# A change to a kernel

A Trainium2 kernel in Tile for eight cores. Each change is traced through the code before it is run; then its result is given, and at the end why.

## The inputs

From the reference program:

~~~python
D_MODEL = 2048
BATCH = 1
SEQ = 256
DEPTH = 1
PLE_DIM = 256
EPS = 1e-6
GM_CHUNK = 128
GM_GROUP_DIM = 128
GM_GROUPS = D_MODEL // 256
GM_WIDTH = GM_GROUPS * GM_GROUP_DIM
DN_HEAD_DIM = 128
DN_HEADS = D_MODEL // DN_HEAD_DIM
DN_WIDTH = DN_HEADS * DN_HEAD_DIM
DN_CONV = 4
DN_CHUNK = 64
D_FF = ((-(-(8 * D_MODEL) // 3) + 255) // 256) * 256
IN_SIZES = (2 * GM_WIDTH, 3 * DN_WIDTH, DN_WIDTH, DN_HEADS, DN_HEADS, 2 * D_MODEL)
IN_WIDTH = sum(IN_SIZES)
IN_SPLIT_POINTS = tuple(int(c) for c in np.cumsum(IN_SIZES)[:-1])
kernel_name = "hybrid_gmlp_gated_deltanet_block"
~~~

The reference program's inputs, by name, type and shape, before any split over the cores:

~~~text
x: bfloat16 [1, 256, 2048]
p: bfloat16 [1, 1, 256, 256]
norm_mix: bfloat16 [1, 2048]
w_in: bfloat16 [1, 2048, 14368]
gm_v_norm: bfloat16 [1, 1024]
gm_w_s: bfloat16 [1, 8, 128, 128]
gm_b_s: bfloat16 [1, 8, 128]
dn_conv_w: bfloat16 [1, 4, 6144]
dn_a_log: bfloat16 [1, 16]
dn_dt_bias: bfloat16 [1, 16]
dn_out_norm: bfloat16 [1, 128]
w_branch_a: bfloat16 [1, 1024, 2048]
w_branch_b: bfloat16 [1, 2048, 2048]
w_out: bfloat16 [1, 2048, 2048]
norm_ffn: bfloat16 [1, 2048]
w_gate_up: bfloat16 [1, 2048, 11264]
w_down: bfloat16 [1, 5632, 2048]
ple_norm: bfloat16 [1, 2048]
w_ple_gate: bfloat16 [1, 2048, 2048]
w_ple_proj: bfloat16 [1, 256, 2048]
norm_final: bfloat16 [2048]
~~~

## The kernel

This version passes the check below. Parts that the changes do not touch are left out, as marked.

~~~python
import numpy as np
import ml_dtypes
from concourse import mybir
import concourse.bass as bass
F16 = mybir.dt.float16
F32 = mybir.dt.float32
BF = mybir.dt.bfloat16
ACT = mybir.ActivationFunctionType
ALU = mybir.AluOpType
EPS = 1e-6
ALL = ("core_a", "core_b", "hbm")
GROUPS = [list(range(8))]
DFF = 5632
FC = DFF // 8
def input_shard_spec():
    return {
        "gm_v_norm": (None, ALL),
        "gm_w_s": (None, ALL, None, None),
        "gm_b_s": (None, ALL, None),
        "dn_a_log": (None, ALL),
        "dn_dt_bias": (None, ALL),
        "w_branch_a": (None, None, ALL),
# ... lines 23 to 31 left out
def _constants():
    j = np.arange(128)[:, None]
    i = np.arange(128)[None, :]
    same = (j // 64) == (i // 64)
    f32 = [np.eye(128), (same & (j <= i)), same]
    f16 = [same & (j <= i), same & (i < j)]
    for b in (1, 2, 4, 8, 16, 32):
        blk = (j // (2 * b)) == (i // (2 * b))
        low = blk & (j % (2 * b) >= b) & (i % (2 * b) < b)
        f16.append(-1.0 * low)
    c32 = np.concatenate([np.asarray(t, np.float32) for t in f32], axis=1)
    c16 = np.concatenate([np.asarray(t, np.float16) for t in f16], axis=1)
    return np.ascontiguousarray(c32), np.ascontiguousarray(c16)
def kernel(tc, ins, outs):
    nc = tc.nc
    out = outs[0]
    pid = nc.partition_id()
    vpid = pid
    V, S, G, T = nc.vector, nc.scalar, nc.gpsimd, nc.tensor
# ... lines 51 to 55 left out
    with es:
        P = es.enter_context(tc.sbuf_pool(name="main", bufs=1))
        W2 = es.enter_context(tc.sbuf_pool(name="work2", bufs=2))
        MM = es.enter_context(tc.psum_pool(name="mm", bufs=2))
        DN = es.enter_context(tc.psum_pool(name="dn", bufs=5))
        TP = es.enter_context(tc.psum_pool(name="tp", bufs=1))
        WR = es.enter_context(tc.sbuf_pool(name="ring", bufs=10))
# ... lines 63 to 65 left out
        PA = stage_a.__enter__()
        def ring(shape, dt, name):
            return WR.tile(shape, dt, name=name, tag="w")
        def x8(shape, dt, name):
            return X8.tile(shape, dt, name=name, tag="x")
        def y4(shape, dt, name):
            return Y4.tile(shape, dt, name=name, tag="y")
        def mm_ps(name):
            return MM.tile([128, 512], F32, name=name, tag="mm")
        def dn_ps(name, shape, dt=F32):
            return DN.tile(shape, dt, name=name, tag="dn")
        def tp_ps(name, shape, dt=F16):
            return TP.tile(shape, dt, name=name, tag="tp")
        w_in = ins["w_in"][0].rearrange("(k p) n -> p k n", p=128)
        x_d = ins["x"][0].rearrange("(t p) d -> p t d", p=128)
        nm = lambda a, r: a.rearrange("(r f) -> r f", f=128)
        prma = PA.tile([16, 128], BF, name="prma")
        nc.sync.dma_start(out=prma[:], in_=nm(ins["norm_mix"][0], 16))
        x_sb = x8([128, 2, 2048], BF, "x_sb")
# ... lines 85 to 87 left out
        prmc = PA.tile([24, 128], BF, name="prmc")
        prmb = PA.tile([6, 128], BF, name="prmb")
        bulk = []
        def load(dst, src, throttle=False):
            ins_ = nc.sync.dma_start(out=dst, in_=src)
            if throttle:
                tc.add_manual_dep(
                    ins_.ins, bulk[-3].ins.name,
                    mybir.DependencyInfo(mybir.DependencyClass.Sync, mybir.DependencyReason.DATA),
                    reason="bulk loads in flight",
                )
            bulk.append(ins_)
        def wcols(name, base, n, split=2, between=()):
            t = ring([128, 16, n], BF, name)
            step = 16 // split
            between = list(between)
            for k in range(0, 16, step):
                load(t[:, k : k + step, :], w_in[:, k : k + step, bass.ds(pid * n + base, n)])
                if between:
                    small(*between.pop(0))
            return t
        def small(dst, src):
            nc.sync.dma_start(out=dst, in_=src)
        cw = ins["dn_conv_w"][0].rearrange("j (s f) -> (j s) f", s=3)
        cw_h = [(prmc[h * 12 : h * 12 + 12, :], cw[:, bass.ds(pid * 256 + h * 128, 128)]) for h in range(2)]
        alog = PA.tile([128, 2], BF, name="alog")
        dtb = PA.tile([128, 2], BF, name="dtb")
        wk = wcols("wk", 4096, 256, 4, [*cw_h, (dtb[:], ins["dn_dt_bias"][0:1, :].to_broadcast([128, 2]))])
        wba = PA.tile([128, 16, 32], BF, name="wba")
        load(wba[:], w_in[:, :, 10240:10272])
        c32 = P.tile([128, 384], F32, name="c32")
        load(c32[:], c32_d[:])
        c16 = P.tile([128, 8 * 128], F16, name="c16")
        load(c16[:], c16_d[:])
        wq = wcols("wq", 2048, 256, 2, [(alog[:], ins["dn_a_log"][0:1, :].to_broadcast([128, 2])), (prmb[0:2, :], nm(ins["norm_ffn"][0], 2))])
        wv = wcols("wv", 6144, 256, 2, [(prmb[2:4, :], nm(ins["ple_norm"][0], 2)), (prmb[4:5, :], nm(ins["gm_v_norm"][0], 1))])
        small(prmb[5:6, :], nm(ins["dn_out_norm"][0], 1))
        wz = wcols("wz", 8192, 256)
        wgm = ring([128, 16, 256], BF, "wgm")
        for base, o in ((1024, 0), (0, 128)):
            for k in (0, 8):
                load(wgm[:, k : k + 8, o : o + 128], w_in[:, k : k + 8, bass.ds(pid * 128 + base, 128)])
        ws_sb = PA.tile([128, 128], BF, name="ws_sb")
        small(ws_sb[:], ins["gm_w_s"][0, 0])
        bs_bc = PA.tile([128, 128], BF, name="bs_bc")
        small(bs_bc[:], ins["gm_b_s"][0].to_broadcast([128, 128]))
# ... lines 134 to 147 left out
        FCH = [(0, 256), (256, 256), (512, 192)]
        wgu = {}
        for f0, fn, kn in ((0, 256, 8), (256, 448, 4)):
            for k in range(0, 16, kn):
# ... lines 152 to 159 left out
                for kk in range(kn):
                    if f0 == 0:
                        wgu[0, k + kk] = t_[:, kk]
                    else:
                        wgu[1, k + kk] = t_[:, kk, :, 0:256]
                        wgu[2, k + kk] = t_[:, kk, :, 256:448]
            if f0 == 0:
                x_own = P.tile([128, 2, 256], BF, name="x_own")
                load(x_own[:], x_d[:, :, bass.ds(pid * 256, 256)])
                pT_in = P.tile([128, 2, 256], BF, name="p_sb")
                load(pT_in[:], ins["p"][0, 0].rearrange("(t p) d -> p t d", p=128))
                wpp = P.tile([128, 2, 256], BF, name="w_pp")
                load(wpp[:], ins["w_ple_proj"][0].rearrange("(k p) n -> p k n", p=128))
                gfin = P.tile([128, 256], BF, name="gfin")
                load(gfin[:], ins["norm_final"][:].unsqueeze(0).to_broadcast([128, 256]))
        I32 = c32[:, 0:128]
        U32 = c32[:, 128:256]
        B32 = c32[:, 256:384]
        m_incl = c16[:, 0:128]
        m_strict = c16[:, 128:256]
        m_lvl = [c16[:, 256 + 128 * l : 384 + 128 * l] for l in range(6)]
        warm = tp_ps("warm", [128, 512], F32)
        wsrc = P.tile([128, 512], BF, name="wsrc")
        V.memset(wsrc[:], 1.0)
        for _ in range(9):
            T.matmul(warm[:], lhsT=wsrc[:, 0:128], rhs=wsrc[:], start=True, stop=True)
        from concourse.masks import make_identity
        idb = P.tile([128, 128], BF, name="idb")
        make_identity(nc, idb[:])
        idh = P.tile([128, 128], F16, name="idh")
        idh_op = V.tensor_copy(idh[:], idb[:])
        onesb = P.tile([128, 128], BF, name="onesb")
        V.memset(onesb[:], 1.0)
        mhalf = P.tile([128, 16], F32, name="mhalf")
        V.memset(mhalf[:], -0.5)
        ones32 = P.tile([128, 16], F32, name="ones32")
        V.memset(ones32[:], 1.0)
        r2048 = P.tile([128, 4], F32, name="r2048")
        V.memset(r2048[:], 1.0 / 2048)
        tl0 = P.tile([128, 1], F32, name="tl0")
        S.activation(tl0[:], mhalf[:, 0:1], ACT.Softplus)
        def bc(ap, n):
            return ap.to_broadcast([128, n])
        def rstd(ss, n, d, name, scale=1.0):
            t = W2.tile([128, n], F32, name="rs_t", tag=f"rs_t{n}")
            q = 1.0 / (scale * scale)
            V.tensor_scalar(out=t[:], in0=ss, scalar1=q / d, scalar2=q * EPS, op0=ALU.mult, op1=ALU.add)
            r = P.tile([128, n], F32, name=name)
            G.tensor_tensor(out=r[:], in0=t[:], in1=mhalf[:, :n], op=ALU.pow)
            return r
        vn = PA.tile([128, 2, 4, 128], F16, name="vn")
        V.memset(vn[:], 0.0)
        qdz = PA.tile([128, 2, 2, 2, 128], F16, name="qdz")
        V.memset(qdz[:], 0.0)
        g_mix = P.tile([128, 16], F32, name="g_mix")
        ppa = dn_ps("ppa", [128, 16], BF)
        T.transpose(ppa[:], prma[:], idb[0:16, 0:16])
        gm_op = V.tensor_copy(g_mix[:], ppa[:])
        for _ in range(4):
            T.matmul(warm[:], lhsT=wsrc[:, 0:128], rhs=wsrc[:], start=True, stop=True)
        act6 = PA.tile([128, 6, 256], F16, name="act6")
        xj = act6[:].rearrange("p a b -> p (a b)").bitcast(BF)
        hT = x8([128, 16, 256], F16, "hT")
        def after(inst, other, reason="activation table groups"):
            tc.add_manual_dep(
                inst.ins, other.ins.name,
                mybir.DependencyInfo(mybir.DependencyClass.NoSync, mybir.DependencyReason.DATA),
                reason=reason,
            )
        dg = [PA.tile([128, 128], F16, name=f"dg{t}") for t in range(2)]
        def sq_act(t, a, b, acc):
            return S.activation(xj[:, 0 : b - a], x_sb[:, t, a:b], ACT.Square, accum_out=acc)
        def sq_dve(t, a, b, acc):
            return V.scalar_tensor_tensor(
                out=xj[:, 512 : 512 + b - a], in0=x_sb[:, t, a:b], scalar=1.0, in1=x_sb[:, t, a:b],
                op0=ALU.mult, op1=ALU.mult, accum_out=acc,
            )
        xss = [W2.tile([128, 4], F32, name="xss", tag="xss") for t in range(2)]
        for t in range(2):
            for c in range(2):
                sq_act(t, c * 1024, c * 1024 + 512, xss[t][:, 2 * c : 2 * c + 1])
                last_sq = sq_dve(t, c * 1024 + 512, c * 1024 + 1024, xss[t][:, 2 * c + 1 : 2 * c + 2])
                if t == 0 and c == 1:
                    after(last_sq, idh_op, "identity early")
            st = W2.tile([128, 1], F32, name="xst", tag="xst")
            xjk = W2.tile([128, 4], F32, name="xjk", tag="xjk")
            xj_op = V.scalar_tensor_tensor(
                out=xjk[:], in0=xss[t][:], scalar=EPS * 512, in1=r2048[:, 0:4], op0=ALU.add, op1=ALU.mult, accum_out=st[:],
            )
            r = P.tile([128, 1], F32, name=f"xr{t}")
            G.tensor_tensor(out=r[:], in0=st[:], in1=mhalf[:, :1], op=ALU.pow)
            if t == 1:
                after(xj_op, dg_op, "first half first")
            if t == 0:
                after(xj_op, gm_op, "gains early")
            dg_op = V.tensor_scalar(out=dg[t][:], in0=idh[:], scalar1=r[:, 0:1], scalar2=None, op0=ALU.mult)
        for t in range(2):
            for q in range(4):
                ps = dn_ps("xT", [128, 4, 128])
                for k in range(4):
                    kk = q * 4 + k
                    T.matmul(ps[:, k, :], lhsT=x_sb[:, t, kk * 128 : kk * 128 + 128], rhs=dg[t][:], start=True, stop=True)
                if q == 1 or (t == 1 and q == 3):
                    for k in range(4):
                        kk = q * 4 + k
                        S.activation(hT[:, kk, t * 128 : (t + 1) * 128], ps[:, k, :], ACT.Copy, scale=g_mix[:, kk : kk + 1])
                else:
                    V.tensor_tensor(
                        out=hT[:, q * 4 : q * 4 + 4, t * 128 : (t + 1) * 128], in0=ps[:],
                        in1=g_mix[:, q * 4 : q * 4 + 4].unsqueeze(2).to_broadcast([128, 4, 128]), op=ALU.mult,
                    )
        def proj_fm(w, c0, n=256):
            ps = mm_ps("pfm")
            for k in range(16):
                T.matmul(ps[:, :n], lhsT=w[:, k, c0 : c0 + 128], rhs=hT[:, k, :], start=(k == 0), stop=(k == 15))
            return ps
        run = {}
        def open_run(dsts, n):
            run["with"] = tc.collective(replica_groups=GROUPS, shared_outs=dsts, sems=n)
            run["cc"] = run["with"].__enter__()
            run["sems"] = list(run["cc"].sems)
        def close_run():
            run["with"].__exit__(None, None, None)
        def allgather(dst, src, pattern, **how):
            sem = run["sems"].pop(0)
            inc = run["cc"].remote_dma_broadcast_einops(dst, src, remote_sem=sem, **(how or {"repeat": pattern}))
            run["cc"].wait_inc(sem, inc, acquire=[dst])
        def alltoall(dst, src, pattern):
            allgather(dst, src, None, rearrange=pattern)
        ya_all = y4([128, 8, 256], F16, "ya_all")
        yb_all = [y4([128, 8, 2, 128], F16, f"yb_all{t}") for t in range(2)]
        vss_all = P.tile([128, 8, 2], F32, name="vss_all")
# ... lines 292 to 295 left out
        x1s_all = [P.tile([128, 8, 1], F32, name=f"x1s_all{t}") for t in range(2)]
# ... lines 297 to 300 left out
        cwb = P.tile([128, 24], BF, name="cwb")
# ... lines 302 to 304 left out
        prmT = P.tile([128, 30], F32, name="prmT")
        ppb = tp_ps("ppb", [128, 6], BF)
        T.transpose(ppb[:], prmb[:], idb[0:6, 0:6])
        V.tensor_copy(prmT[:, 24:30], ppb[:])
        g_gmv = prmT[:, 28:29]
        g_dno = P.tile([128, 1], F32, name="g_dno")
        V.tensor_scalar(out=g_dno[:], in0=prmT[:, 29:30], scalar1=0.5, scalar2=None, op0=ALU.mult)
        diag = PA.tile([128, 24, 128], BF, name="diag")
        pre = PA.tile([128, 6, 260], F16, name="pre")
        V.memset(pre[:, :, 0:3], 0.0)
        sq = PA.tile([128, 4, 256], BF, name="sq")
        def conv_diag(sidx):
            dv = diag[:].rearrange("p (g s) f -> p s g f", s=3)[:, sidx]
            cv = cwb[:].rearrange("p (g s) -> p s g", s=3)[:, sidx]
            (G if sidx == 2 else V).tensor_tensor(
                out=dv, in0=idb[:].unsqueeze(1).to_broadcast([128, 8, 128]), in1=cv.unsqueeze(2).to_broadcast([128, 8, 128]), op=ALU.mult
            )
        def conv_in(sidx, h, w):
            ti = sidx * 2 + h
            ps = proj_fm(w, h * 128)
            S.copy(pre[:, ti, 3:259], ps[:, :256])
        def conv(sidx, h):
            ti = sidx * 2 + h
            pc = mm_ps("pconv")[:, :256]
            for j in range(4):
                T.matmul(
                    pc, lhsT=diag[:, h * 12 + j * 3 + sidx, :], rhs=pre[:, ti, j : j + 256],
                    start=(j == 0), stop=(j == 3),
                )
            th = W2.tile([128, 256], F32, name="cth", tag="cth")
            after(S.activation(th[:], pc, ACT.Tanh, scale=0.5), first_sp)
            V.scalar_tensor_tensor(out=act6[:, ti, :], in0=th[:], scalar=1.0, in1=pc, op0=ALU.add, op1=ALU.mult)
            if sidx < 2:
                V.tensor_tensor(out=sq[:, ti, :], in0=act6[:, ti, :], in1=act6[:, ti, :], op=ALU.mult)
        pba = dn_ps("pba", [128, 2, 32])
        for t in range(2):
            for k in range(16):
                T.matmul(
                    pba[:, t, :], lhsT=hT[:, k, t * 128 : (t + 1) * 128], rhs=wba[:, k, :],
                    start=(k == 0), stop=(k == 15),
                )
        sm = lambda name: PA.tile([128, 2, 2], F32, name=name)
        zz, bb, gg = sm("zz"), sm("bb"), sm("gg")
        V.tensor_tensor(
            out=zz[:], in0=pba[:, :, bass.ds(vpid * 2 + 16, 2)], in1=dtb[:].unsqueeze(1).to_broadcast([128, 2, 2]), op=ALU.add
        )
        first_sp = S.activation(zz[:], zz[:], ACT.Softplus)
        V.tensor_copy(bb[:], pba[:, :, bass.ds(vpid * 2, 2)])
        ea = PA.tile([128, 2], F32, name="ea")
        after(S.activation(ea[:], alog[:], ACT.Exp), first_sp)
        V.scalar_tensor_tensor(
            out=gg[:], in0=zz[:], scalar=-1.0, in1=ea[:].unsqueeze(1).to_broadcast([128, 2, 2]),
            op0=ALU.mult, op1=ALU.mult,
        )
        conv_diag(1)
        conv_in(1, 0, wk)
        conv_in(1, 1, wk)
        growp = dn_ps("growp", [128, 4, 128])
        pg = dn_ps("pg", [128, 8])
        ggf = gg[:].rearrange("p t h -> p (t h)")
        g3 = PA.tile([128, 3, 4], BF, name="g3")
        gr = PA.tile([128, 4], F32, name="gr")
        V.tensor_copy(g3[:, 0, :], ggf)
        V.tensor_tensor(out=gr[:], in0=ggf, in1=g3[:, 0, :], op=ALU.subtract)
        V.tensor_copy(g3[:, 1, :], gr[:])
        V.tensor_tensor(out=g3[:, 2, :], in0=gr[:], in1=g3[:, 1, :], op=ALU.subtract)
# ... lines 371 to 375 left out
        gcs = PA.tile([128, 8], F32, name="gcs")
        V.tensor_copy(gcs[:], pg[:])
        dec = PA.tile([128, 4, 128], F32, name="dec")
# ... lines 379 to 383 left out
        beta = PA.tile([128, 4], F32, name="beta")
        V.tensor_scalar(out=beta[:], in0=tb[:].rearrange("p t h -> p (t h)"), scalar1=1.0, scalar2=0.5, op0=ALU.add, op1=ALU.mult)
        bhalf = PA.tile([128, 4], F32, name="bhalf")
        V.tensor_scalar(out=bhalf[:], in0=beta[:], scalar1=0.5, scalar2=None, op0=ALU.mult)
        def l2(s):
            pn = dn_ps("pn", [128, 2, 2])
            for t in range(2):
                for h in range(2):
                    T.matmul(pn[:, t, h : h + 1], lhsT=sq[:, 2 * s + h, t * 128 : (t + 1) * 128], rhs=onesb[:, 0:1], start=True, stop=True)
            nt = PA.tile([128, 4], F32, name=f"nt{s}")
            scale = 128.0 if s == 0 else 1.0
            V.tensor_scalar(out=nt[:], in0=pn[:].rearrange("p t h -> p (t h)"), scalar1=4.0 * EPS, scalar2=scale, op0=ALU.add, op1=ALU.mult)
            return nt
        conv(1, 0)
        conv(1, 1)
        kbg = PA.tile([128, 4, 128], F16, name="kbg")
        ktl = PA.tile([128, 4, 128], F16, name="ktl")
        vb = PA.tile([128, 4, 128], F16, name="vb")
        M = PA.tile([128, 4, 128], F16, name="M")
        Y = PA.tile([128, 4, 128], F16, name="Y")
        Ml = [PA.tile([128, 4, 128], F16, name=f"Ml{l}") for l in range(5)]
        qkT = PA.tile([128, 4, 128], F16, name="qkT")
        X = [PA.tile([128, 4, 128], F16, name=f"X{i}") for i in range(2)]
        Xt = [PA.tile([128, 4, 128], F16, name=f"Xt{i}") for i in range(2)]
        W1 = PA.tile([128, 4, 128], F16, name="W1")
        nwT = PA.tile([128, 4, 128], F16, name="nwT")
        Sst = [PA.tile([128, 2, 128], F16, name=f"Sst{i}") for i in range(2)]
        on = PA.tile([128, 4, 128], F16, name="on")
        yb = [P.tile([128, 2, 128], F16, name=f"yb{t}") for t in range(2)]
        nk = l2(1)
        rc = PA.tile([128, 4], F32, name="rc")
        V.reciprocal(rc[:], nk[:])
        bn = PA.tile([128, 4], F32, name="bn")
# ... lines 417 to 481 left out
        decq = PA.tile([128, 4, 128], F32, name="decq")
        G.tensor_tensor(out=decq[:], in0=dec[:], in1=m_incl.unsqueeze(1).to_broadcast([128, 4, 128]), op=ALU.mult)
        egc = PA.tile([128, 4], F32, name="egc")
        S.activation(egc[:], gcs[:, 0:4], ACT.Exp)
        etl = PA.tile([128, 4], F32, name="etl")
        V.tensor_sub(etl[:], gcs[:, 4:8], gcs[:, 0:4])
        S.activation(etl[:], etl[:], ACT.Exp)
        egrow = PA.tile([128, 4, 128], F32, name="egrow")
        last_exp = S.activation(egrow[:], growp[:], ACT.Exp)
        egl = PA.tile([128, 4], F32, name="egl")
        V.tensor_copy(egl[:, 0:2], egrow[:, 0:2, 127])
        V.tensor_copy(egl[:, 2:4], egrow[:, 2:4, 63])
        kgs = PA.tile([128, 4], F32, name="kgs")
        V.scalar_tensor_tensor(out=kgs[:], in0=egc[:], scalar=-1.0, in1=bn[:], op0=ALU.mult, op1=ALU.mult)
        vbs = PA.tile([128, 4], F32, name="vbs")
        G.tensor_tensor(out=vbs[:], in0=nk[:], in1=mhalf[:, :4], op=ALU.pow)
        after(V.tensor_mul(vbs[:], vbs[:], bhalf[:]), x0_op, "system first")
        nq = l2(0)
        nqe = PA.tile([128, 4], F32, name="nqe")
        V.tensor_scalar(out=nqe[:], in0=nq[:], scalar1=EPS, scalar2=None, op0=ALU.mult)
# ... lines 502 to 508 left out
        zs = PA.tile([128, 2, 256], F16, name="zs")
# ... lines 510 to 530 left out
        def chain(inst, key):
            if key in chains:
                after(inst, chains[key], "accumulation group order")
            chains[key] = inst
        def closed(inst, key):
            tc.add_manual_dep(
                inst.ins, chains[key].ins.name,
                mybir.DependencyInfo(mybir.DependencyClass.Sync, mybir.DependencyReason.DATA),
                reason="accumulation group closed",
            )
        pvs, pos, oss_, ptos = {}, {}, {}, {}
        first = lambda n: n == 0
        def scan_u(n):
            t = n // 2
            pvs[n] = dn_ps("pv", [128, 2, 128])
            for h in range(2):
                a = 2 * t + h
                chain(T.matmul(pvs[n][:, h, :], lhsT=Ti[a], rhs=vb[:, a, :], start=h == 0, stop=first(n) and h == 1), ("pv", n))
        def scan_v(n):
            t, c = n // 2, n % 2
            r = slice(c * 64, c * 64 + 64)
            for h in range(2):
                if not first(n):
                    chain(T.matmul(pvs[n][:, h, :], lhsT=nwT[:, 2 * t + h, :], rhs=Sst[n % 2][:, h, :], start=False, stop=h == 1), ("pv", n))
            closed(S.copy(vn[r, c, 2 * t : 2 * t + 2, :], pvs[n][r, :, :]), ("pv", n))
        egi = PA.tile([128, 2, 2, 128], F16, name="egi")
# ... lines 557 to 564 left out
        def scan_e(n):
            psns[n] = dn_ps("psn", [128, 2, 128])
            for h in range(2):
                chain(T.matmul(psns[n][:, h, :], lhsT=egi[:, n - 1, h, :], rhs=Sst[n % 2][:, h, :], start=h == 0, stop=False), ("psn", n))
        def scan_s(n):
            t, c = n // 2, n % 2
            if first(n):
                psns[n] = dn_ps("psn", [128, 2, 128])
            for h in range(2):
                a = 2 * t + h
                chain(
                    T.matmul(psns[n][:, h, :], lhsT=ktl[:, a, :], rhs=vn[:, c, a, :], start=first(n) and h == 0, stop=h == 1),
                    ("psn", n),
                )
            closed(V.tensor_copy(Sst[1 - n % 2][:], psns[n][:]), ("psn", n))
        def scan_o(n):
            t, c = n // 2, n % 2
            if c == 0:
                pos[t] = dn_ps("po", [128, 2, 128])
            for h in range(2):
                a = 2 * t + h
                chain(T.matmul(pos[t][:, h, :], lhsT=qkT[:, a, :], rhs=vn[:, c, a, :], start=c == 0 and h == 0, stop=False), ("po", t))
                if not first(n):
                    chain(
                        T.matmul(pos[t][:, h, :], lhsT=qdz[:, h, t, c, :], rhs=Sst[n % 2][:, h, :], start=False, stop=c == 1 and h == 1),
                        ("po", t),
                    )
        def out_stats(t):
            oss = W2.tile([128, 2], F32, name="oss", tag="oss")
            jk = W2.tile([128, 2, 128], BF, name="ojunk", tag="ojunk")
            for h in range(2):
                closed(S.activation(jk[:, h, :], pos[t][:, h, :], ACT.Square, accum_out=oss[:, h : h + 1]), ("po", t))
            V.scalar_tensor_tensor(out=oss[:], in0=oss[:], scalar=1.0 / 128, in1=nqe[:, 2 * t : 2 * t + 2], op0=ALU.mult, op1=ALU.add)
            oss_[t] = P.tile([128, 2], F32, name=f"ro{t}")
            G.tensor_tensor(out=oss_[t][:], in0=oss[:], in1=mhalf[:, :2], op=ALU.pow)
        def out_norm(t):
            ro = oss_[t]
            S.activation(on[:, 2 * t, :], pos[t][:, 0, :], ACT.Copy, scale=ro[:, 0:1])
            V.tensor_scalar(out=on[:, 2 * t + 1, :], in0=pos[t][:, 1, :], scalar1=ro[:, 1:2], scalar2=None, op0=ALU.mult)
        def out_send(t):
            sl = slice(t * 128, (t + 1) * 128)
            pto = tp_ps("pto", [128, 2, 128])
            for h in range(2):
                T.transpose(pto[:, h, :], on[:, 2 * t + h, :], idh[:])
            V.scalar_tensor_tensor(
                out=yb[t][:], in0=pto[:], scalar=g_dno[:, 0:1], in1=zs[:, :, sl], op0=ALU.mult, op1=ALU.mult
            )
            allgather(yb_all[t][:], yb[t][:], "R p h f -> S p R h f")
        gv = PA.tile([128, 2, 128], F32, name="gv")
        vss = P.tile([128, 2], F32, name="vss")
        for t in range(2):
            ps = mm_ps("pgv")
            for k in range(16):
                T.matmul(ps[:, :128], lhsT=hT[:, k, t * 128 : (t + 1) * 128], rhs=wgm[:, k, 0:128], start=(k == 0), stop=(k == 15))
            gi_ = S.activation(gv[:, t, :], ps[:, :128], ACT.Gelu)
            after(gi_, last_exp)
            jk = W2.tile([128, 128], BF, name="gjunk", tag="gjunk")
            S.activation(jk[:], gv[:, t, :], ACT.Square, accum_out=vss[:, t : t + 1])
        allgather(vss_all[:], vss[:], "R p f -> S p R f")
        uT = PA.tile([128, 256], F32, name="uT")
        ps = proj_fm(wgm, 128)
        last_gelu = S.activation(uT[:], ps[:, :256], ACT.Gelu)
        after(last_gelu, gi_)
        wst = PA.tile([128, 128], BF, name="wst")
        psw = tp_ps("psw", [128, 128], BF)
        T.transpose(psw[:], ws_sb[:], idb[:])
        causal = PA.tile([128, 128], BF, name="causal")
        V.memset(causal[:], 1.0)
        G.affine_select(out=causal[:], in_=causal[:], pattern=[[1, 128]], compare_op=ALU.is_ge, fill=0.0, base=0, channel_multiplier=-1)
        V.tensor_tensor(out=wst[:], in0=psw[:], in1=causal[:], op=ALU.mult)
        rvs = {}
        def gate_stats():
            vst = P.tile([128, 2], F32, name="vst")
            V.tensor_reduce(out=vst[:], in_=vss_all[:].rearrange("p r t -> p t r"), axis=mybir.AxisListType.X, op=ALU.add)
            rvs[0] = rstd(vst[:], 2, 1024, "rv")
        def gate_norm():
            rvs[1] = PA.tile([128, 2, 128], F16, name="vnorm")
            for t in range(2):
                V.tensor_scalar(out=rvs[1][:, t, :], in0=gv[:, t, :], scalar1=rvs[0][:, t : t + 1], scalar2=None, op0=ALU.mult)
        def gate_mix():
            psv = dn_ps("psv", [128, 2, 128])
            for t in range(2):
                T.matmul(psv[:, t, :], lhsT=rvs[1][:, t, :], rhs=wst[:], start=True, stop=True)
            ya = P.tile([128, 256], F16, name="ya")
            yat = PA.tile([128, 2, 128], F32, name="yat")
            V.scalar_tensor_tensor(
                out=yat[:], in0=psv[:], scalar=g_gmv, in1=bs_bc[:].unsqueeze(1).to_broadcast([128, 2, 128]),
                op0=ALU.mult, op1=ALU.add,
            )
            V.tensor_tensor(out=ya[:], in0=yat[:].rearrange("p t i -> p (t i)"), in1=uT[:], op=ALU.mult)
            allgather(ya_all[:], ya[:], "R p f -> S p R f")
        fillers = []
        def queue_proj(w, c0, t, evac):
            box = {}
            def step(k):
                if k == 0:
                    box["ps"] = mm_ps("pfill")
                T.matmul(
                    box["ps"][:, :128], lhsT=w[:, k, c0 : c0 + 128], rhs=hT[:, k, t * 128 : (t + 1) * 128],
                    start=(k == 0), stop=(k == 15),
                )
                if k == 15:
                    evac(box["ps"])
            for k in range(16):
                fillers.append((step, k))
        def fill(n):
            for _ in range(min(n, len(fillers))):
                f, k = fillers.pop(0)
                f(k)
        def z_evac(h, t):
            def evac(ps):
                th = W2.tile([128, 128], F32, name="zth", tag="zth")
                S.activation(th[:], ps[:, :128], ACT.Tanh, scale=0.5)
                V.scalar_tensor_tensor(
                    out=zs[:, h, t * 128 : (t + 1) * 128], in0=th[:], scalar=1.0, in1=ps[:, :128], op0=ALU.add, op1=ALU.mult
                )
            return evac
        gates = P.tile([128, 4, 256], F32, name="gates")
        def gate_evac(gi, t):
            return lambda ps: S.activation(gates[:, gi, t * 128 : (t + 1) * 128], ps[:, :128], ACT.Tanh, scale=0.5)
# ... lines 685 to 687 left out
        for t in range(2):
            for gi in range(4):
                queue_proj(wga if gi < 2 else wgb, (gi % 2) * 128, t, gate_evac(gi, t))
        ET = mybir.EngineType
        order = tc.manual_schedule(engines={ET.PE, ET.Activation, ET.DVE, ET.Pool})
        order.__enter__()
        scan_u(0)
        scan_u(1)
# ... lines 696 to 728 left out
        xT = P.tile([128, 2, 256], BF, name="xT_own")
        xgT = P.tile([128, 2, 256], F32, name="xgT")
        gsc = P.tile([128, 4], F32, name="gsc")
        gh = P.tile([128, 2], F32, name="gh")
        def x_prep():
            px = dn_ps("pxo", [128, 2, 256], BF)
            for m in range(2):
                for t in range(2):
                    T.transpose(px[:, m, t * 128 : (t + 1) * 128], x_own[:, t, m * 128 : (m + 1) * 128], idb[:])
            V.tensor_copy(xT[:], px[:])
            V.tensor_tensor(out=xgT[:], in0=px[:], in1=gsc[:, 0:2].unsqueeze(2).to_broadcast([128, 2, 256]), op=ALU.mult)
        pT = P.tile([128, 2, 256], BF, name="pT")
        pph = P.tile([128, 2, 256], F16, name="pph")
        def p_tr():
            pst = dn_ps("pst", [128, 2, 256], BF)
            for t in range(2):
                for k in range(2):
                    T.transpose(pst[:, k, t * 128 : (t + 1) * 128], pT_in[:, t, k * 128 : (k + 1) * 128], idb[:])
            V.tensor_copy(pT[:], pst[:])
        def p_proj():
            ps = mm_ps("pph_ps")
            for t in range(2):
                for k in range(2):
                    T.matmul(ps[:, t * 256 : (t + 1) * 256], lhsT=pT[:, k, t * 128 : (t + 1) * 128], rhs=wpp[:, k, :], start=(k == 0), stop=(k == 1))
            S.mul(pph[:].rearrange("p t f -> p (t f)"), ps[:], 0.5)
            S.mul(gfs[:], gfin[:], 1.0 / 64.0)
        gfs = P.tile([128, 256], F16, name="gfs")
        V.tensor_scalar(out=gsc[:], in0=prmT[:, 24:28], scalar1=1.0 / 16.0, scalar2=None, op0=ALU.mult)
        V.tensor_scalar(out=gh[:], in0=prmT[:, 24:26], scalar1=1.0 / 32.0, scalar2=None, op0=ALU.mult)
        stage_a.__exit__(None, None, None)
        PB = es.enter_context(tc.sbuf_pool(name="stageB", bufs=1, reuse_waits="tile"))
        PW = [(0, 128), (128, 128)]
        mT = [P.tile([128, 2, 128], F16, name=f"mT{t}") for t in range(2)]
        x1T = PB.tile([128, 2, 2, 128], F32, name="x1T")
        x1g = PB.tile([128, 2, 2, 128], F32, name="x1g")
        wd = [ring([128, 2, 2048], BF, f"w_d{q}") for q in range(3)]
        wpg = ring([128, 16, 256], BF, "w_pg")
        def late_loads(inst):
            def late(dst, src):
                tc.add_manual_dep(
                    nc.sync.dma_start(out=dst, in_=src).ins, inst.ins.name,
                    mybir.DependencyInfo(mybir.DependencyClass.Sync, mybir.DependencyReason.DATA),
                    reason="exchanges first",
                )
# ... lines 773 to 779 left out
        x1h = PB.tile([128, 2, 2, 128], F16, name="x1h")
        x1p = PB.tile([128, 2, 2, 128], F16, name="x1p")
        x2p = PB.tile([128, 2, 2, 128], F16, name="x2p")
        x1s = P.tile([128, 2], F32, name="x1s")
        x2s = P.tile([128, 2], F32, name="x2s")
        x2_all_ = x8([128, 2, 2, 8, 128], F16, "x2_all")
        x2_all = [[x2_all_[:, t, m] for m in range(2)] for t in range(2)]
        x2s_all = [P.tile([128, 8, 1], F32, name=f"x2s_all{t}") for t in range(2)]
        x3p = [P.tile([128, 130], F32, name=f"x3p{t}") for t in range(2)]
        x3_all = [PB.tile([128, 8, 130], F32, name=f"x3_all{t}") for t in range(2)]
        rsp = [[PB.tile([128, 8, PW[c][1]], F16, name=f"rsp{t}{c}") for c in range(2)] for t in range(2)]
        rs_all = [[PB.tile([128, 8, 128], F16, name=f"rs_all{t}{m}") for m in range(2)] for t in range(2)]
        x2h = PB.tile([128, 2, 256], F16, name="x2h")
        fT = PB.tile([128, 2, 6, 128], F16, name="fT")
        ma = P.tile([128, 2, 2, 128], F32, name="ma")
# ... lines 795 to 808 left out
        def branch_mm(t, m):
            if m == 0:
                pbs[t] = mm_ps("pb")
            for k in range(16):
                T.matmul(
                    pbs[t][:, m * 128 : (m + 1) * 128], lhsT=wba_b[:, k, m * 128 : (m + 1) * 128],
                    rhs=yb_all[t][:, k // 2, k % 2, :], start=(k == 0), stop=(k == 15),
                )
        def branch_send(t):
            sl = slice(t * 128, (t + 1) * 128)
            tmp = W2.tile([128, 2, 128], F32, name="mtmp", tag="mtmp")
            V.scalar_tensor_tensor(out=tmp[:], in0=gates[:, 2:4, sl], scalar=1.0, in1=pbs[t][:, :256].rearrange("p (m i) -> p m i", m=2), op0=ALU.add, op1=ALU.mult)
            last_ = V.tensor_tensor(out=mT[t][:], in0=tmp[:], in1=ma[:, t], op=ALU.add)
            allgather(mT_all[t], mT[t][:], "R p h f -> S p R h f")
            return last_
        xhs = {}
        def square_sum(src, acc, q):
            jk = W2.tile([128, 256], BF, name="njunk", tag="njunk")
            S.activation(jk[:, : src.shape[-1]], src, ACT.Square, scale=(q / 2048.0) ** 0.5, accum_out=acc)
        def recv_rstd(sums, name, q):
            n = sums.shape[2]
            ss = W2.tile([128, 1], F32, name="rss", tag="rss")
            jk = W2.tile([128, 8, n], F32, name="sjunk", tag=f"sjunk{n}")
            V.scalar_tensor_tensor(
                out=jk[:], in0=sums, scalar=q * EPS / (8 * n), in1=ones32[:, : 8 * n].rearrange("p (r n) -> p r n", r=8),
                op0=ALU.add, op1=ALU.mult, accum_out=ss[:],
            )
            r = P.tile([128, 1], F32, name=name)
            G.tensor_tensor(out=r[:], in0=ss[:], in1=mhalf[:, 0:1], op=ALU.pow)
            return r
        QF, QP, QZ = 1.0 / 256, 1.0 / 64, 1.0 / 4096
        def attn_out(t):
# ... lines 841 to 853 left out
            xhs[t] = x1h[:, t]
        def token_sums(t, acc, q, dst):
            pt = tp_ps("ptn", [128, 2, 128])
            for m in range(2):
                T.transpose(pt[:, m, :], xhs[t][:, m, :], idh[:])
            square_sum(pt[:].rearrange("p m f -> p (m f)"), acc, q)
            allgather(dst, acc, "R p f -> S p R f")
            return pt
# ... lines 862 to 875 left out
        def up_act(t, ci):
            ps, fn, r = ups[t, ci], FCH[ci][1], rf[t]
            sg = W2.tile([128, 256], F32, name="sg", tag="sg")
            S.activation(sg[:, :fn], ps[:, :fn], ACT.Silu, scale=r[:, 0:1])
            ft = W2.tile([128, 256], F16, name="ft", tag="ft")
            V.scalar_tensor_tensor(
                out=ft[:, :fn], in0=ps[:, fn : 2 * fn], scalar=r[:, 0:1], in1=sg[:, :fn], op0=ALU.mult, op1=ALU.mult
            )
            fts[t, ci] = ft
# ... lines 885 to 897 left out
        DG = [(0, 0, 4), (0, 4, 4), (1, 0, 4), (1, 4, 2), (1, 6, 2)]
        pds = {}
        def down_mm(t, gi, ms):
            c, s0, ns = DG[gi]
            o, pw = PW[c]
# ... lines 903 to 913 left out
        def ffn_down(t):
            down_mm(t, 0, [0, 1, 2, 3])
            down_mm(t, 1, [0, 1, 2, 3])
            up_tr(t, 2)
            down_mm(t, 2, [0, 1])
            down_mm(t, 0, [4, 5])
            down_mm(t, 1, [4, 5])
            down_mm(t, 2, [2, 3, 4, 5])
            down_mm(t, 3, [0, 1, 2, 3, 4, 5])
            down_mm(t, 4, [0, 1, 2, 3, 4, 5])
        def residual2(t, m):
            ps = dn_ps("prs", [128, 128])
            for r in range(8):
                T.matmul(ps[:], lhsT=rs_all[t][m][:, r, :], rhs=idh[:], start=(r == 0), stop=(r == 7))
            V.scalar_tensor_tensor(out=x2p[:, t, m, :], in0=ps[:], scalar=gsc[:, 2 + m : 3 + m], in1=x1g[:, t, m, :], op0=ALU.mult, op1=ALU.add)
            allgather(x2_all[t][m], x2p[:, t, m, :], "R p f -> S p R f")
            if t == 0:
                if m == 0:
                    xhs[t] = W2.tile([128, 2, 128], F16, name="xh", tag="xh")
                V.tensor_tensor(out=xhs[t][:, m, :], in0=ps[:], in1=x1T[:, t, m, :], op=ALU.add)
        ptoks = {}
        def residual2_tok(t, m):
            if m == 0:
                ptoks[t] = [dn_ps("ptok", [128, 2, 128]), None]
            ps = ptoks[t][0]
            for r in range(8):
                T.matmul(ps[:, m, :], lhsT=idh[:], rhs=rs_all[t][m][:, r, :], start=(r == 0), stop=False)
            T.matmul(ps[:, m, :], lhsT=x1h[:, t, m, :], rhs=idh[:], start=False, stop=True)
        def residual2_sums(t):
            if t in ptoks:
                pt = ptoks[t][0]
                square_sum(pt[:].rearrange("p m f -> p (m f)"), x2s[:, t : t + 1], QP)
                allgather(x2s_all[t][:], x2s[:, t : t + 1], "R p f -> S p R f")
            else:
                pt = token_sums(t, x2s[:, t : t + 1], QP, x2s_all[t][:])
            V.tensor_tensor(out=x2h[:, t, :], in0=pt[:].rearrange("p m f -> p (m f)"), in1=pph[:, t, :], op=ALU.add)
        pples = {}
        def ple_mm(t, m, n):
            if m == 0:
                pples[t, n] = dn_ps("pple", [128, 128])
            for r in range(8):
                T.matmul(
                    pples[t, n][:], lhsT=x2_all[t][m][:, r, :], rhs=wpg[:, 2 * r + m, n * 128 : (n + 1) * 128],
                    start=(m == 0 and r == 0), stop=(m == 1 and r == 7),
                )
        rps = {}
        def ple_rstd(t):
            rps[t] = recv_rstd(x2s_all[t][:], f"rp{t}", QP)
        def ple(t, ns):
            sl = [slice(n * 128, (n + 1) * 128) for n in range(2)]
            th, x3 = {}, {}
            for n in ns:
                th[n] = W2.tile([128, 128], F16, name="th", tag="th")
                S.activation(th[n][:], pples[t, n][:], ACT.Tanh, scale=rps[t][:, 0:1])
            for n in ns:
                x3[n] = W2.tile([128, 128], F16, name="x3", tag="x3")
# ... lines 970 to 977 left out
        def finish(t):
            r = recv_rstd(x3_all[t][:, :, 128:130], f"rz{t}", QZ)
            ob = y4([128, 8, 256], BF, f"ob{t}")
            ov = out[0, t * 128 : (t + 1) * 128, :].rearrange("p (r f) -> p r f", r=8)
            src = lambda a, b: x3_all[t][:, a:b, 0:128].bitcast(F16)
            V.tensor_scalar(out=ob[:, 0:2, :], in0=src(0, 2), scalar1=r[:, 0:1], scalar2=None, op0=ALU.mult)
            S.activation(ob[:, 5:8, :], src(5, 8), ACT.Copy, scale=r[:, 0:1])
            V.tensor_scalar(out=ob[:, 2:5, :], in0=src(2, 5), scalar1=r[:, 0:1], scalar2=None, op0=ALU.mult)
            for a, b in ((0, 2), (2, 5), (5, 8)):
                (S if a == 5 else nc.sync).dma_start(out=ov[:, a:b, :], in_=ob[:, a:b, :])
        def keep_warm(n):
            ps = dn_ps("keep", [128, 512])
            for _ in range(n):
                T.matmul(ps[:], lhsT=wsrc[:, 0:128], rhs=wsrc[:], start=True, stop=True)
# ... lines 992 to 1004 left out
        tl = W2.tile([128, 1], F32, name="silu_load", tag="xst")
# ... lines 1006 to 1063 left out
~~~

## The check

Each version is built for the chip and then run in the instruction-level simulator with its race detector on. The run must end, and the outputs must be finite and agree with the reference within bounds. A version can fail by a data race, a semaphore race, a deadlock, NaN or inf, wrong values, a read of memory that it has not written, or a refusal by the build. The simulator fills memory that was never written with NaN and refuses most reads of bytes that still belong to an earlier tile. Tile gives a tile its slot at its first write; tiles of one tag take their slots in the order in which the code first writes them, while other ready work may be reordered; a deadlock over slots is found when the kernel is built.

## Change 1, to the kernel above

~~~diff
--- before.py
+++ after.py
@@ -33,8 +33,8 @@
     j = np.arange(128)[:, None]
     i = np.arange(128)[None, :]
     same = (j // 64) == (i // 64)
-    f32 = [np.eye(128), (same & (j <= i)), same]
-    f16 = [same & (j <= i), same & (i < j)]
+    f32 = [(same & (j <= i)), same]
+    f16 = [same & (j <= i)]
     for b in (1, 2, 4, 8, 16, 32):
         blk = (j // (2 * b)) == (i // (2 * b))
         low = blk & (j % (2 * b) >= b) & (i % (2 * b) < b)
@@ -112,14 +112,14 @@
         cw_h = [(prmc[h * 12 : h * 12 + 12, :], cw[:, bass.ds(pid * 256 + h * 128, 128)]) for h in range(2)]
         alog = PA.tile([128, 2], BF, name="alog")
         dtb = PA.tile([128, 2], BF, name="dtb")
-        wk = wcols("wk", 4096, 256, 4, [*cw_h, (dtb[:], ins["dn_dt_bias"][0:1, :].to_broadcast([128, 2]))])
+        wk = wcols("wk", 4096, 256, 4, [*cw_h, (dtb[:], ins["dn_dt_bias"][0:1, :].to_broadcast([128, 2])), (alog[:], ins["dn_a_log"][0:1, :].to_broadcast([128, 2]))])
         wba = PA.tile([128, 16, 32], BF, name="wba")
         load(wba[:], w_in[:, :, 10240:10272])
-        c32 = P.tile([128, 384], F32, name="c32")
+        c32 = P.tile([128, 256], F32, name="c32")
         load(c32[:], c32_d[:])
-        c16 = P.tile([128, 8 * 128], F16, name="c16")
+        c16 = P.tile([128, 7 * 128], F16, name="c16")
         load(c16[:], c16_d[:])
-        wq = wcols("wq", 2048, 256, 2, [(alog[:], ins["dn_a_log"][0:1, :].to_broadcast([128, 2])), (prmb[0:2, :], nm(ins["norm_ffn"][0], 2))])
+        wq = wcols("wq", 2048, 256, 2, [(prmb[0:2, :], nm(ins["norm_ffn"][0], 2))])
         wv = wcols("wv", 6144, 256, 2, [(prmb[2:4, :], nm(ins["ple_norm"][0], 2)), (prmb[4:5, :], nm(ins["gm_v_norm"][0], 1))])
         small(prmb[5:6, :], nm(ins["dn_out_norm"][0], 1))
         wz = wcols("wz", 8192, 256)
@@ -172,16 +172,14 @@
                 load(wpp[:], ins["w_ple_proj"][0].rearrange("(k p) n -> p k n", p=128))
                 gfin = P.tile([128, 256], BF, name="gfin")
                 load(gfin[:], ins["norm_final"][:].unsqueeze(0).to_broadcast([128, 256]))
-        I32 = c32[:, 0:128]
-        U32 = c32[:, 128:256]
-        B32 = c32[:, 256:384]
+        U32 = c32[:, 0:128]
+        B32 = c32[:, 128:256]
         m_incl = c16[:, 0:128]
-        m_strict = c16[:, 128:256]
-        m_lvl = [c16[:, 256 + 128 * l : 384 + 128 * l] for l in range(6)]
+        m_lvl = [c16[:, 128 + 128 * l : 256 + 128 * l] for l in range(6)]
         warm = tp_ps("warm", [128, 512], F32)
         wsrc = P.tile([128, 512], BF, name="wsrc")
         V.memset(wsrc[:], 1.0)
-        for _ in range(9):
+        for _ in range(3):
             T.matmul(warm[:], lhsT=wsrc[:, 0:128], rhs=wsrc[:], start=True, stop=True)
         from concourse.masks import make_identity
         idb = P.tile([128, 128], BF, name="idb")
@@ -194,6 +192,8 @@
         V.memset(mhalf[:], -0.5)
         ones32 = P.tile([128, 16], F32, name="ones32")
         V.memset(ones32[:], 1.0)
+        eul = P.tile([128, 2], F32, name="eul")
+        V.memset(eul[:], float(np.e))
         r2048 = P.tile([128, 4], F32, name="r2048")
         V.memset(r2048[:], 1.0 / 2048)
         tl0 = P.tile([128, 1], F32, name="tl0")
@@ -214,9 +214,7 @@
         g_mix = P.tile([128, 16], F32, name="g_mix")
         ppa = dn_ps("ppa", [128, 16], BF)
         T.transpose(ppa[:], prma[:], idb[0:16, 0:16])
-        gm_op = V.tensor_copy(g_mix[:], ppa[:])
-        for _ in range(4):
-            T.matmul(warm[:], lhsT=wsrc[:, 0:128], rhs=wsrc[:], start=True, stop=True)
+        V.tensor_copy(g_mix[:], ppa[:])
         act6 = PA.tile([128, 6, 256], F16, name="act6")
         xj = act6[:].rearrange("p a b -> p (a b)").bitcast(BF)
         hT = x8([128, 16, 256], F16, "hT")
@@ -226,48 +224,55 @@
                 mybir.DependencyInfo(mybir.DependencyClass.NoSync, mybir.DependencyReason.DATA),
                 reason=reason,
             )
-        dg = [PA.tile([128, 128], F16, name=f"dg{t}") for t in range(2)]
-        def sq_act(t, a, b, acc):
-            return S.activation(xj[:, 0 : b - a], x_sb[:, t, a:b], ACT.Square, accum_out=acc)
-        def sq_dve(t, a, b, acc):
-            return V.scalar_tensor_tensor(
-                out=xj[:, 512 : 512 + b - a], in0=x_sb[:, t, a:b], scalar=1.0, in1=x_sb[:, t, a:b],
-                op0=ALU.mult, op1=ALU.mult, accum_out=acc,
-            )
-        xss = [W2.tile([128, 4], F32, name="xss", tag="xss") for t in range(2)]
+        xss = [W2.tile([128, 2], F32, name="xss", tag="xss") for t in range(2)]
+        xr, xj_ops = [], []
         for t in range(2):
             for c in range(2):
-                sq_act(t, c * 1024, c * 1024 + 512, xss[t][:, 2 * c : 2 * c + 1])
-                last_sq = sq_dve(t, c * 1024 + 512, c * 1024 + 1024, xss[t][:, 2 * c + 1 : 2 * c + 2])
-                if t == 0 and c == 1:
-                    after(last_sq, idh_op, "identity early")
+                sq_op = S.activation(xj[:, 0:1024], x_sb[:, t, c * 1024 : c * 1024 + 1024], ACT.Square, accum_out=xss[t][:, c : c + 1])
             st = W2.tile([128, 1], F32, name="xst", tag="xst")
-            xjk = W2.tile([128, 4], F32, name="xjk", tag="xjk")
-            xj_op = V.scalar_tensor_tensor(
-                out=xjk[:], in0=xss[t][:], scalar=EPS * 512, in1=r2048[:, 0:4], op0=ALU.add, op1=ALU.mult, accum_out=st[:],
-            )
+            xjk = W2.tile([128, 2], F32, name="xjk", tag="xjk")
+            xj_ops.append(V.scalar_tensor_tensor(
+                out=xjk[:], in0=xss[t][:], scalar=EPS * 1024, in1=r2048[:, 0:2], op0=ALU.add, op1=ALU.mult, accum_out=st[:],
+            ))
             r = P.tile([128, 1], F32, name=f"xr{t}")
             G.tensor_tensor(out=r[:], in0=st[:], in1=mhalf[:, :1], op=ALU.pow)
-            if t == 1:
-                after(xj_op, dg_op, "first half first")
-            if t == 0:
-                after(xj_op, gm_op, "gains early")
-            dg_op = V.tensor_scalar(out=dg[t][:], in0=idh[:], scalar1=r[:, 0:1], scalar2=None, op0=ALU.mult)
+            xr.append(r)
+        ev = None
         for t in range(2):
             for q in range(4):
-                ps = dn_ps("xT", [128, 4, 128])
+                ps = dn_ps("xT", [128, 4, 128], BF)
                 for k in range(4):
                     kk = q * 4 + k
-                    T.matmul(ps[:, k, :], lhsT=x_sb[:, t, kk * 128 : kk * 128 + 128], rhs=dg[t][:], start=True, stop=True)
-                if q == 1 or (t == 1 and q == 3):
+                    lt_ = T.transpose(ps[:, k, :], x_sb[:, t, kk * 128 : kk * 128 + 128], idb[:])
+                if t == 1 and q == 3:
                     for k in range(4):
                         kk = q * 4 + k
-                        S.activation(hT[:, kk, t * 128 : (t + 1) * 128], ps[:, k, :], ACT.Copy, scale=g_mix[:, kk : kk + 1])
+                        after(S.activation(
+                            hT[:, kk, t * 128 : (t + 1) * 128], ps[:, k, :], ACT.Copy, scale=g_mix[:, kk : kk + 1]
+                        ), sq_op, "squares first")
                 else:
-                    V.tensor_tensor(
+                    ev2 = V.tensor_tensor(
                         out=hT[:, q * 4 : q * 4 + 4, t * 128 : (t + 1) * 128], in0=ps[:],
                         in1=g_mix[:, q * 4 : q * 4 + 4].unsqueeze(2).to_broadcast([128, 4, 128]), op=ALU.mult,
                     )
+                    if ev is not None:
+                        after(ev2, ev, "in order")
+                    ev = ev2
+                    if t == 1 and q == 1:
+                        after(xj_ops[0], ev, "evacuation first")
+                    if t == 1 and q == 2:
+                        after(xj_ops[1], ev, "evacuation first")
+                if q < 3 or t == 0:
+                    after(T.matmul(warm[:], lhsT=wsrc[:, 0:128], rhs=wsrc[:], start=True, stop=True), lt_, "between transposes")
+        sq = PA.tile([128, 4, 256], BF, name="sq")
+        dg32 = sq[:].rearrange("p a b -> p (a b)").bitcast(F32)[:, 0:256].rearrange("p (t i) -> p t i", t=2)
+        for t in range(2):
+            V.tensor_scalar(out=dg32[:, t, :], in0=idh[:], scalar1=xr[t][:, 0:1], scalar2=None, op0=ALU.mult)
+        prb = dn_ps("prb", [128, 2, 128])
+        for t in range(2):
+            T.matmul(prb[:, t, :], lhsT=ones32[:, 0:1].to_broadcast([128, 128]), rhs=dg32[:, t, :], start=True, stop=True)
+        rbc = P.tile([128, 256], F32, name="rbc")
+        S.copy(rbc[:], prb[:].rearrange("p t i -> p (t i)"))
         def proj_fm(w, c0, n=256):
             ps = mm_ps("pfm")
             for k in range(16):
@@ -312,7 +317,6 @@
         diag = PA.tile([128, 24, 128], BF, name="diag")
         pre = PA.tile([128, 6, 260], F16, name="pre")
         V.memset(pre[:, :, 0:3], 0.0)
-        sq = PA.tile([128, 4, 256], BF, name="sq")
         def conv_diag(sidx):
             dv = diag[:].rearrange("p (g s) f -> p s g f", s=3)[:, sidx]
             cv = cwb[:].rearrange("p (g s) -> p s g", s=3)[:, sidx]
@@ -322,7 +326,7 @@
         def conv_in(sidx, h, w):
             ti = sidx * 2 + h
             ps = proj_fm(w, h * 128)
-            S.copy(pre[:, ti, 3:259], ps[:, :256])
+            V.tensor_tensor(out=pre[:, ti, 3:259], in0=ps[:, :256], in1=rbc[:], op=ALU.mult)
         def conv(sidx, h):
             ti = sidx * 2 + h
             pc = mm_ps("pconv")[:, :256]
@@ -345,13 +349,15 @@
                 )
         sm = lambda name: PA.tile([128, 2, 2], F32, name=name)
         zz, bb, gg = sm("zz"), sm("bb"), sm("gg")
-        V.tensor_tensor(
-            out=zz[:], in0=pba[:, :, bass.ds(vpid * 2 + 16, 2)], in1=dtb[:].unsqueeze(1).to_broadcast([128, 2, 2]), op=ALU.add
-        )
+        for t in range(2):
+            V.scalar_tensor_tensor(
+                out=zz[:, t, :], in0=pba[:, t, bass.ds(vpid * 2 + 16, 2)], scalar=xr[t][:, 0:1], in1=dtb[:], op0=ALU.mult, op1=ALU.add
+            )
         first_sp = S.activation(zz[:], zz[:], ACT.Softplus)
-        V.tensor_copy(bb[:], pba[:, :, bass.ds(vpid * 2, 2)])
+        for t in range(2):
+            V.tensor_scalar(out=bb[:, t, :], in0=pba[:, t, bass.ds(vpid * 2, 2)], scalar1=xr[t][:, 0:1], scalar2=None, op0=ALU.mult)
         ea = PA.tile([128, 2], F32, name="ea")
-        after(S.activation(ea[:], alog[:], ACT.Exp), first_sp)
+        G.tensor_tensor(out=ea[:], in0=eul[:], in1=alog[:], op=ALU.pow)
         V.scalar_tensor_tensor(
             out=gg[:], in0=zz[:], scalar=-1.0, in1=ea[:].unsqueeze(1).to_broadcast([128, 2, 2]),
             op0=ALU.mult, op1=ALU.mult,
@@ -616,14 +622,15 @@
             ps = mm_ps("pgv")
             for k in range(16):
                 T.matmul(ps[:, :128], lhsT=hT[:, k, t * 128 : (t + 1) * 128], rhs=wgm[:, k, 0:128], start=(k == 0), stop=(k == 15))
-            gi_ = S.activation(gv[:, t, :], ps[:, :128], ACT.Gelu)
+            gi_ = S.activation(gv[:, t, :], ps[:, :128], ACT.Gelu, scale=xr[t][:, 0:1])
             after(gi_, last_exp)
             jk = W2.tile([128, 128], BF, name="gjunk", tag="gjunk")
             S.activation(jk[:], gv[:, t, :], ACT.Square, accum_out=vss[:, t : t + 1])
         allgather(vss_all[:], vss[:], "R p f -> S p R f")
         uT = PA.tile([128, 256], F32, name="uT")
         ps = proj_fm(wgm, 128)
-        last_gelu = S.activation(uT[:], ps[:, :256], ACT.Gelu)
+        V.tensor_tensor(out=uT[:], in0=ps[:, :256], in1=rbc[:], op=ALU.mult)
+        last_gelu = S.activation(uT[:], uT[:], ACT.Gelu)
         after(last_gelu, gi_)
         wst = PA.tile([128, 128], BF, name="wst")
         psw = tp_ps("psw", [128, 128], BF)
@@ -674,14 +681,20 @@
         def z_evac(h, t):
             def evac(ps):
                 th = W2.tile([128, 128], F32, name="zth", tag="zth")
-                S.activation(th[:], ps[:, :128], ACT.Tanh, scale=0.5)
+                zr = W2.tile([128, 256], F32, name="zr", tag="cth")[:, 0:128]
+                V.tensor_tensor(out=zr, in0=ps[:, :128], in1=rbc[:, t * 128 : (t + 1) * 128], op=ALU.mult)
+                S.activation(th[:], zr, ACT.Tanh, scale=0.5)
                 V.scalar_tensor_tensor(
-                    out=zs[:, h, t * 128 : (t + 1) * 128], in0=th[:], scalar=1.0, in1=ps[:, :128], op0=ALU.add, op1=ALU.mult
+                    out=zs[:, h, t * 128 : (t + 1) * 128], in0=th[:], scalar=1.0, in1=zr, op0=ALU.add, op1=ALU.mult
                 )
             return evac
         gates = P.tile([128, 4, 256], F32, name="gates")
         def gate_evac(gi, t):
-            return lambda ps: S.activation(gates[:, gi, t * 128 : (t + 1) * 128], ps[:, :128], ACT.Tanh, scale=0.5)
+            def evac(ps):
+                g_ = gates[:, gi, t * 128 : (t + 1) * 128]
+                V.tensor_tensor(out=g_, in0=ps[:, :128], in1=rbc[:, t * 128 : (t + 1) * 128], op=ALU.mult)
+                S.activation(g_, g_, ACT.Tanh, scale=0.5)
+            return evac
         for t in range(2):
             for h in range(2):
                 queue_proj(wz, h * 128, t, z_evac(h, t))
~~~

### Trace

1. Hunks in order.
- Constants: the identity leaves the f32 list and the strict mask leaves f16.
- Loads: `alog` moves from `wq` to `wk`; c32 is 256 wide, c16 is 896.
- Views: `I32` and `m_strict` go; U32, B32 and m_lvl are re-indexed.
- Warm loop: 9 becomes 3, and the later 4 go. New tile `eul`.
- Norm: squares run on ScalarE only; `dg` goes; x is transposed raw into BF PSUM tiles of tag dn; the xj ops get edges to evacuations; warm matmuls are interleaved.
- `sq` is allocated earlier; views dg32, tile prb and tile rbc are new.
- Consumers of hT: conv_in, zz, bb, gv, uT, z and gates now multiply by r. `ea` comes from a GpSimd pow.
- z_evac takes a tile zr of tag cth.

2. Do the constant slices match? f32 holds two 128-blocks: U at 0:128, B at 128:256, width 256. f16 holds m_incl and six levels, 7*128 = 896. `m_lvl[0]` is 128:256, l=2 is 384:512, and l=5 is 768:896. Each level follows its generator in order. The declaration of `c32_d` and `c16_d` is left out, as is part of the inverse code, so a remaining use of `I32` or `m_strict` there cannot be judged. No printed line uses either.

3. Is every small load still issued? `wcols("wk", ..., 4, ...)` has step 4 and k = 0, 4, 8, 12. It pops cw_h[0], cw_h[1], dtb, alog: four items, four trips. For wq, split 2 gives two trips for one item, and `if between` guards the empty list. prmb rows 0:2, 2:4, 4:5 and 5:6 are all still loaded. Closed.

4. Is the statistic right? For t=0, c=0 reads columns 0:1024 into xss[:,0:1] and c=1 reads 1024:2048 into xss[:,1:2]. xj has 1536 BF elements, so 0:1024 fits. The sum of (xss + EPS*1024)/2048 over two columns is sum/2048 + EPS. r2048 has four columns and two are read. Power -0.5 gives r. All four squares write the same xj range on one engine, and nobody reads that range before act6 is produced.

5. Are the transposes legal? Each `T.transpose(ps[:, k, :], x_sb..., idb[:])` has BF input, identity and output. The output is 128 contiguous 2-byte elements starting at byte 256*k. The Trainium skill's PSUM page says a 2-byte transpose writes aligned pairs; even length and 4-byte start keep each element in place. It also clears the bank's bits, but nothing in that bank accumulates. The tile takes 1024 bytes. VectorE and ScalarE may read BF from PSUM. hT becomes x*g without r; F16 holds that for ordinary bf16 activations.

6. Can the edges from the xj ops to later evacuations close a cycle? xj_ops[0] must follow the VectorE evacuation of t=1, q=1; xj_ops[1] follows that of t=1, q=2. That evacuation needs its four transposes, g_mix and the previous evacuation. Transposes need x_sb and idb, no longer r. dn tiles are ppa, then xT 0 to 7: the sixth allocation (t=1, q=0) reuses ppa's slot, freed by the g_mix copy, and t=1, q=1 and q=2 reuse those of t=0, q=0 and q=1, freed by evacuations. The last xT reuses the slot of t=0, q=2. None waits on xr.

7. In this loop xss, xst and xjk each have two tiles for two slots, so neither xj op needs a release. The ScalarE evacuation at t=1, q=3 waits on sq_op, which waits on x_sb and the earlier squares. The graph is acyclic. An edge whose target is traced later than its source is new in the printed code (the old ones point backwards); `add_manual_dep` takes instruction names and draws the edge at compile time, and scheduling happens on context exit, so both exist by then. Some doubt about the builder remains.

8. Does the warm tile hold up? `warm` takes the one tp slot; its last matmul is at t=1, q=2. `ppb` is first written after it in code, so it waits for a finished tile. The edge to `lt_` is PE to PE, earlier to later. q<3 or t==0 gives seven matmuls of [128,512] F32, exactly one bank. Nothing reads them.

9. Who writes dg32 before prb? sq is 1024 BF = 2048 bytes, viewed as 512 F32; 0:256 becomes [2,128]. VectorE writes both t from idh (F16) and xr. The matmul has an all-ones F32 stationary operand by step 0 and an F32 moving operand, so out[m,i] = sum over k of delta(k,i)*r[k] = r[i]. Both operands are F32. Columns of t=0 and t=1 are disjoint in one bank; the second start clears bits, not data, and each group is one matmul. prb is 1024 bytes.

10. Can conv overwrite sq before prb reads it? `sq[:, ti, :]` is written in conv; sq is the same tile as the view, and Tile tracks the read, so the write waits. l2 reads sq[2s+h], written by conv for sidx 0 and 1. Closed.

11. Is each printed hT consumer scaled once?
- proj_fm output is [feature, token 0:256]; conv_in and uT multiply by rbc, with tokens along the free axis. Zero columns 0:3 of pre stay zero.
- pba has tokens on partitions: zz = pba*xr[t] + dtb and bb = pba*xr[t], with shapes [128,2].
- pgv uses scale=xr[t], tokens on partitions.
- z and gates use rbc[:, t*128:(t+1)*128] against [feature, token].
The factor is complete and not doubled; tanh(0.5*z) sees z scaled. Every VectorE op has one PSUM tensor input and one SBUF.

12. Is `ea` correct? eul is memset to e on VectorE, F32, [128,2]; alog is BF. e^alog is exp(alog). All operands are in SBUF, which GpSimd requires, and pow is already the op used there. Its data dependences cover the memset, the DMA and the later stt.

13. Does zr on tag cth deadlock? cth has two slots; conv writes th on ScalarE and frees it at the VectorE stt. zr is written by VectorE, read by ScalarE Tanh and then by the stt. Under manual order each step follows code order: V multiply, S tanh, V stt. The mm slot is freed after the V multiply, and the next mm_ps(k=0) waits only on earlier-coded work. For gates, V then S in place on F32 is ordered by data.

14. Space: P gains rbc 1024 and eul, and loses 512 + 256; PA loses two dg tiles of 256. Growth is small.

15. Weighing. No printed line gives a race, a cycle, an unwritten read or a wrong factor. The riskiest access is the sq bytes reused as dg32, closed by both views belonging to one tracked tile. Residual risk is the forward-pointing edge and left-out uses of removed names. The forecast is a pass.

Verdict before the run: it passes the check (chance of passing: 80 in 100).

### Result

The version passed the check.

## Why change 1 passed

A near version deadlocked:

~~~text
concourse.bass_interp.DeadlockException: Deadlock detected!
Tile pb_1497 (needed by I-1498, InstMatmult from kernel.py::826) is waiting for a slot of tag 'mm' of pool 'mm' (bufs=2); all of that tag's slots are held by pa_1479, pfill_1460.
If the tiles on a line above must be live at the same time, raise bufs= for their tag or give some of them another tag.
Core 0, ins I-1200, BassTilePoolBoundary (release boundary of pool stageA) from kernel.py::771 deadlocked waiting for instruction I-1477, InstTensorTensor from kernel.py::695 to complete in instruction I-1200
[cut]
~~~

From that version to this one:

~~~diff
--- before.py
+++ after.py
@@ -272,5 +272,5 @@
         for t in range(2):
             T.matmul(prb[:, t, :], lhsT=ones32[:, 0:1].to_broadcast([128, 128]), rhs=dg32[:, t, :], start=True, stop=True)
-        rbc = PA.tile([128, 256], F32, name="rbc")
+        rbc = P.tile([128, 256], F32, name="rbc")
         S.copy(rbc[:], prb[:].rearrange("p t i -> p (t i)"))
         def proj_fm(w, c0, n=256):
~~~

The easiest place to break is the lifetime of `rbc`. `gate_evac` and `z_evac` now read it, and those closures run whenever `fill` reaches step 15 of a queued projection. The calls that drain `fillers` are left out, so their place relative to `stage_a.__exit__(None, None, None)` is not visible.

The line that keeps it right is `rbc = P.tile([128, 256], F32, name="rbc")`. `P` stays open to the end, so closing stage A waits for no reader on account of `rbc`.

The near version differs only in `PA.tile`. Its message has I-1200, the release boundary of pool stageA, waiting for I-1477, an `InstTensorTensor`. Counted from the hunk header `+681`, line 695 is the new multiply in `gate_evac`: its output and PSUM input are not in `PA`, so `rbc` is what ties it to the boundary. Its number is above the boundary's, so it was likely traced after the exit. `pb_1497` waits for an `mm` slot held by `pa_1479` and `pfill_1460`; `pfill_1460` is likely the tile that the multiply evacuates. The printed part of the message does not show the whole cycle.

The rule, from the message: a pool's release boundary waits for the readers of its tiles, so a tile read after the exit can deadlock the build, and a longer pool avoids that.

On a chip. No chip run of this version is shown, and a pass in the simulator leaves that open.

The trace in hindsight. The forecast was right, but the deciding risk was not tested. Step 14 counts `rbc` as growth of `P`, and step 13 checks tags `cth` and `mm`; neither asks which readers run after stage A closes. Step 15 names the `dg32` reuse of `sq` as riskiest, while the near run shows the pool of `rbc` was.

Step 11 is false in "Every VectorE op has one PSUM tensor input and one SBUF": the last operation of `z_evac` takes two SBUF tensors, `th` and `zr`, and `bb` takes one PSUM tensor and a pointer scalar.

The pass settles the forward edges of step 7 and the removed names of step 2. Step 5's F16 range was a guess, settled for the tested inputs only.

To carry over. When a change makes deferred closures read a new tile, find where the closures are drained and check that the tile's pool is still open there; a stage pool that closes earlier can deadlock the build.
